# A change to a kernel

A Trainium2 kernel in Tile. Each change is traced through the code before it is run; then its result is given, and at the end why.

## The inputs

From the reference program:

~~~python
D_MODEL = 1024
BATCH = 1
SEQ = 256
DEPTH = 1
HEAD_DIM = 64
FOX_HEADS = 8
NSA_HEADS = 8
NSA_KV_HEADS = 2
CMP_BLOCK = 32
CMP_STRIDE = 16
CMP_HIDDEN = 256
SLC_BLOCK = 64
SLC_TOPK = 16
WINDOW = 512
Q_BLOCK = 128
N_GROUPS = 4
EXPERTS_PER_GROUP = 4
N_EXPERTS = N_GROUPS * EXPERTS_PER_GROUP
TOP_K_IN_GROUP = 2
D_EXPERT = 512
RMS_EPS = 1e-6
NEG_INF = -1e30
FORCE_SCORE = 1e4
FOX_W = FOX_HEADS * HEAD_DIM
NSA_W = NSA_HEADS * HEAD_DIM
NSA_KV_W = NSA_KV_HEADS * HEAD_DIM
IN_COLS = (FOX_W, FOX_W, FOX_W, FOX_HEADS,
           NSA_W, NSA_KV_W, NSA_KV_W, NSA_KV_W, NSA_KV_W, NSA_KV_W, NSA_KV_W, 3 * NSA_HEADS,
           D_MODEL, D_MODEL)
D_IN = sum(IN_COLS)
kernel_name = "hybrid_fox_nsa_hiermoe_block"
_drawn_inputs = setup_inputs
def setup_inputs(seed: int = 0) -> dict:
    key = jax.random.key(seed)
    ks = jax.random.split(key, 26)
    L = DEPTH
    def nrm(k, shape, scale):
        return jax.random.normal(k, shape, jnp.float32) * scale
    def gain(k, shape):
        return 1.0 + 0.02 * jax.random.normal(k, shape, jnp.float32)
    cmp_in = CMP_BLOCK * HEAD_DIM
    return {
        "x": nrm(ks[0], (BATCH, SEQ, D_MODEL), 1.0),
        "norm_mix_g": gain(ks[1], (L, D_MODEL)),
        "w_in": nrm(ks[2], (L, D_MODEL, D_IN), D_MODEL ** -0.5),
        "b_forget": jnp.linspace(1.0, 6.0, FOX_HEADS, dtype=jnp.float32)[None, :] + nrm(ks[3], (L, FOX_HEADS), 0.1),
        "fox_q_g": gain(ks[4], (L, HEAD_DIM)),
        "fox_k_g": gain(ks[5], (L, HEAD_DIM)),
        "nsa_q_g": gain(ks[6], (L, HEAD_DIM)),
        "nsa_k_g": gain(ks[7], (L, HEAD_DIM)),
        "cmp_k_w1": nrm(ks[8], (L, cmp_in, CMP_HIDDEN), cmp_in ** -0.5),
        "cmp_k_w2": nrm(ks[9], (L, CMP_HIDDEN, HEAD_DIM), CMP_HIDDEN ** -0.5),
        "cmp_k_pos": nrm(ks[10], (L, CMP_BLOCK, HEAD_DIM), 0.1),
        "cmp_v_w1": nrm(ks[11], (L, cmp_in, CMP_HIDDEN), cmp_in ** -0.5),
        "cmp_v_w2": nrm(ks[12], (L, CMP_HIDDEN, HEAD_DIM), CMP_HIDDEN ** -0.5),
        "cmp_v_pos": nrm(ks[13], (L, CMP_BLOCK, HEAD_DIM), 0.1),
        "w_fox_up": nrm(ks[14], (L, FOX_W, D_MODEL), FOX_W ** -0.5),
        "w_nsa_up": nrm(ks[15], (L, NSA_W, D_MODEL), NSA_W ** -0.5),
        "w_out": nrm(ks[16], (L, D_MODEL, D_MODEL), D_MODEL ** -0.5),
        "norm_ffn_g": gain(ks[17], (L, D_MODEL)),
        "w_group": nrm(ks[18], (L, D_MODEL, N_GROUPS), D_MODEL ** -0.5),
        "b_group": nrm(ks[19], (L, N_GROUPS), 0.01),
        "w_router": nrm(ks[20], (L, D_MODEL, N_EXPERTS), D_MODEL ** -0.5),
        "b_router": nrm(ks[21], (L, N_EXPERTS), 0.01),
        "w_gate": nrm(ks[22], (L, N_EXPERTS, D_MODEL, D_EXPERT), D_MODEL ** -0.5),
        "w_up": nrm(ks[23], (L, N_EXPERTS, D_MODEL, D_EXPERT), D_MODEL ** -0.5),
        "w_down": nrm(ks[24], (L, N_EXPERTS, D_EXPERT, D_MODEL), D_EXPERT ** -0.5),
    }
def setup_inputs(seed=0):
    import zlib
    import numpy as np
    out = dict(_drawn_inputs(seed))
    spreads = {}
    factors = {'norm_mix_g': 5.052,
     'fox_q_g': 8.0,
     'fox_k_g': 8.0,
     'nsa_q_g': 8.0,
     'nsa_k_g': 8.0,
     'cmp_k_pos': 5.161,
     'b_group': 46.36,
     'b_router': 55.927,
     'cmp_v_pos': 8.0,
     'norm_ffn_g': 8.0}
    for name, (base, spread) in spreads.items():
        noise = np.random.default_rng([zlib.crc32(name.encode()), seed]).standard_normal(out[name].shape)
        drawn = base * np.exp(spread * noise) if base else spread * noise
        out[name] = __import__('jax').numpy.asarray(drawn.astype(out[name].dtype))
    for name, factor in factors.items():
        out[name] = (out[name] * factor).astype(out[name].dtype)
    return out
~~~

## The kernel

This version passes the check below. Parts that the changes do not touch are left out, as marked.

~~~python
from contextlib import ExitStack
import concourse.bass as bass
import concourse.tile as tile
from concourse import mybir
from concourse.masks import make_identity
from concourse._compat import with_exitstack
F32 = mybir.dt.float32
F32R = mybir.dt.float32r
BF16 = mybir.dt.bfloat16
I32 = mybir.dt.int32
AF = mybir.ActivationFunctionType
ALU = mybir.AluOpType
# ... lines 13 to 16 left out
S = 256
D = 1024
# ... lines 19 to 23 left out
C_FQ, C_FK, C_FV, C_FF, C_NQ, C_KC, C_KW, C_GA, C_GB = 0, 512, 1024, 1536, 1544, 2056, 2568, 2848, 3872
@with_exitstack
def block_kernel(ctx, tc, a, out, dbg=None):
    nc = tc.nc
    V, A, G, T = nc.vector, nc.scalar, nc.gpsimd, nc.tensor
    stages = [ctx.enter_context(ExitStack()) for _ in range(7)]
    keep = ctx.enter_context(tc.tile_pool(name="keep", bufs=1))
    ps = ctx.enter_context(tc.tile_pool(name="ps", bufs=1, space=PSUM))
    names = {"o": ["o0"], "tp": ["tp0", "tp1"], "s": ["s0", "s1"], "z": ["z0", "z1", "z2"]}
    mws = [ctx.enter_context(tc.tile_pool(name="mw0", bufs=1, side="right"))]
# ... lines 34 to 40 left out
    wk = stages[1].enter_context(tc.tile_pool(name="wk", bufs=2, reuse_waits="tile"))
    def bank(shape, kind, dt=F32):
        tag = names[kind].pop(0)
        names[kind].append(tag)
# ... lines 45 to 54 left out
    g_mix, g_ffn = gT[:, 0:8], gT[:, 8:16]
# ... lines 56 to 60 left out
    def add_slots(pool, n):
        for _ in range(n):
            slots_.append((pool, f"m{len(slots_)}"))
    def load_expert(i):
        pr, m, c, e = i // 12, i // 4 % 3, i // 2 % 2, i % 2
        j, fine = i - sum(l < i for l in LATE), False
        if i in LATE:
            w = (wk, rt, lw)[LATE.index(i)].tile([128, 4, 512], F32, name="wl", tag=("gh", "yy", "wl")[LATE.index(i)])
        else:
# ... lines 70 to 72 left out
            if j < FINE:
                first.append(w)
        src = a[("w_gate", "w_up", "w_down")[m]][0, 2 * pr + e].rearrange("(k p) n -> p k n", p=128)
        src = src[:, c * 4:c * 4 + 4] if m < 2 else src[:, :, c * 512:c * 512 + 512]
        if i >= 90:
            rest.append((w, src))
# ... lines 79 to 87 left out
        tiles.setdefault((2 * pr + e, m), {})[c] = w
    def rsqrt(y, v, n, nm):
        u = at.tile([128, 32], F32, name="rs_u", bufs=2)
        P = v.shape[0]
        V.tensor_scalar(y.bitcast(I32), v.bitcast(I32), -0.5, float(0x5f3759df), op0=ALU.mult, op1=ALU.add)
        for _ in range(3):
            V.scalar_tensor_tensor(u[:P, :n], y, -0.5, y, op0=ALU.mult, op1=ALU.mult)
            V.tensor_tensor(u[:P, :n], u[:P, :n], v, op=ALU.mult)
            V.scalar_tensor_tensor(y, u[:P, :n], 1.5, y, op0=ALU.add, op1=ALU.mult)
    def rms_ops(r):
        v, y, u, v4, v16 = (r[:, i:i + 1] for i in range(5))
        nw = [lambda w=w: V.scalar_tensor_tensor(u, y, w, y, op0=ALU.mult, op1=ALU.mult) for w in (v, v4, v16)]
        ny = lambda: V.scalar_tensor_tensor(y, u, 3.0, y, op0=ALU.subtract, op1=ALU.mult)
# ... lines 101 to 103 left out
    def split(Ht, Lt, src, eng=None):
        A.activation(Ht, src, AF.Copy)
        (eng or V).tensor_tensor(Lt, src, Ht.bitcast(F32), op=ALU.subtract)
# ... lines 107 to 114 left out
    line = []
    done_ = {"load": 0, "hi": 0, "lo": 0, "half": 0}
    def next_of(what):
        i = done_[what]
        done_[what] += 1
        return line[i] if i < len(line) else None
    def load(n=1):
        for _ in range(n):
            P = next_of("load")
            if P:
                P["raw"] = raw_of()
                nc.sync.dma_start(out=P["raw"], in_=P["ap"])
    def hi():
        P = next_of("hi")
        if P:
            P["H"] = piece_of("wH")
            A.activation(P["H"], P["raw"], AF.Copy)
    def lo(eng=None):
        P = next_of("lo")
        if P:
            P["L"] = piece_of("wL")
            (eng or V).tensor_tensor(P["L"], P["raw"], P["H"].bitcast(F32), op=ALU.subtract)
    def go():
# ... lines 138 to 144 stand in the diff
            def f(t, P):
                if k0 == 0:
                    p.append(bank([128, 512], "z"))
                ts = slice(t * 128, t * 128 + 128)
                for k in (k0, k0 + 1):
                    T.matmul(p[t], hH[k // 4][:, k % 4, ts], P["H"][:, k - k0], start=(k == 0), stop=False)
                    T.matmul(p[t], hH[k // 4][:, k % 4, ts], P["L"][:, k - k0], start=False, stop=False)
                    T.matmul(p[t], hL[k // 4][:, k % 4, ts], P["H"][:, k - k0], start=False, stop=(k == 7))
# ... lines 153 to 155 left out
        for k0 in range(0, 8, 2):
            line.append({"ap": w_in[:, k0:k0 + 2, c0:c0 + 512], "mm": mm(k0)})
    def col_chunk(ap, K, rH, rL, done):
        p = []
        def mm(k0):
            def f(jj, P):
                if k0 == 0:
                    p.append(bank([128, 2, 256], "z"))
                for k in (k0, k0 + 1):
                    for j in (2 * jj, 2 * jj + 1):
                        o = p[jj][:, j % 2]
                        cs = slice(j * 128, j * 128 + 128)
                        T.matmul(o, P["H"][:, k - k0, cs], rH[k // 4][:, k % 4], start=(k == 0 and j % 2 == 0), stop=False, skip_group_check=True)
                        T.matmul(o, P["H"][:, k - k0, cs], rL[k // 4][:, k % 4], start=False, stop=False, skip_group_check=True)
                        T.matmul(o, P["L"][:, k - k0, cs], rH[k // 4][:, k % 4], start=False, stop=(k == K - 1), skip_group_check=True)
# ... lines 171 to 173 left out
        for k0 in range(0, K, 2):
            line.append({"ap": ap[:, k0:k0 + 2], "mm": mm(k0)})
    hH = [pool.tile([128, 4, S], F32R, name="hH", tag="hH") for pool in (act0, act)]
    hL = [pool.tile([128, 4, S], F32R, name="hL", tag="hL") for pool in (act0, act)]
# ... lines 178 to 188 left out
    with tc.manual_schedule():
# ... lines 190 to 192 left out
        WA = []
        for k in range(0, 8, 2):
            r = raw_of()
            Ht = piece_of("wH")
# ... lines 197 to 199 left out
            WA.append((Ht, r))
        rawB = []
        for i in range(2):
            r = spare[2 + i].rearrange("p a n -> p (a n)")[:, 0:1152].rearrange("p (k n) -> p k n", k=4)
            for c0, c1, c in ((C_KW, C_KW + 280, 0), (C_FF, C_FF + 8, 280)):
                nc.sync.dma_start(out=r[:, :, c:c + c1 - c0], in_=w_in[:, 4 * i:4 * i + 4, c0:c1])
            rawB.append(r)
        make_identity(nc, ident)
        G.iota(dist, pattern=[[-1, 256]], base=128, channel_multiplier=1, allow_small_or_imprecise_dtypes=True)
        dcmp = at.tile([128, 2, 16], F32, name="dcmp")
        G.iota(dcmp, pattern=[[128, 2], [-16, 16]], base=-31, channel_multiplier=1, allow_small_or_imprecise_dtypes=True)
        selv = at.tile([128, 8], F32, name="selv")
        for i in range(4):
            G.iota(selv[32 * i:32 * i + 32], pattern=[[-3, 8]], base=0, channel_multiplier=1, allow_small_or_imprecise_dtypes=True)
        hm = at.tile([128, 8], F32, name="hm")
        G.iota(hm, pattern=[[-16, 8]], base=0, channel_multiplier=1, allow_small_or_imprecise_dtypes=True)
        slot = keep.tile([128, CAP], F32, name="slot")
        G.iota(slot, pattern=[[1, CAP]], base=-1000, channel_multiplier=0, allow_small_or_imprecise_dtypes=True)
        pmc = at.tile([128, 128], F32, name="pmc")
        G.iota(pmc, pattern=[[1, 128]], base=0, channel_multiplier=-1, allow_small_or_imprecise_dtypes=True)
# ... lines 220 to 229 left out
        wr = keep.tile([128, 8, 20], F32, name="wr")
        nc.sync.dma_start(out=wr[:, :, 0:4], in_=a["w_group"][0].rearrange("(k p) n -> p k n", p=128))
        nc.sync.dma_start(out=wr[:, :, 4:20], in_=a["w_router"][0].rearrange("(k p) n -> p k n", p=128))
# ... lines 233 to 244 left out
        A.activation(gT, p[:, :16], AF.Copy)
# ... lines 246 to 251 left out
        def norm(src, k, ts):
            A.activation(hH[k // 4][:, k % 4, ts], src, AF.Copy, scale=g_mix[:, k:k + 1])
            V.scalar_tensor_tensor(hL[k // 4][:, k % 4, ts], src, g_mix[:, k:k + 1], hH[k // 4][:, k % 4, ts].bitcast(F32), op0=ALU.mult, op1=ALU.subtract)
        def mmA(k, t):
            (Ht, _), Lt = WA[k // 2], LA[k // 2]
            ts = slice(t * 128, t * 128 + 128)
            T.matmul(pA[t], hH[k // 4][:, k % 4, ts], Ht[:, k % 2], start=(k == 0), stop=False)
            T.matmul(pA[t], hH[k // 4][:, k % 4, ts], Lt[:, k % 2], start=False, stop=False)
            T.matmul(pA[t], hL[k // 4][:, k % 4, ts], Ht[:, k % 2], start=False, stop=(k == 7))
        LA = [piece_of("wL")]
        tl = [slice(t * 128, t * 128 + 128) for t in range(2)]
# ... lines 263 to 269 left out
        for k in range(2):
            norm(h1[k], k, tl[0])
            split(WA[0][0][:, k], LA[0][:, k], WA[0][1][:, k])
# ... lines 273 to 287 left out
        for k in range(2, 8, 2):
# ... lines 289 to 292 left out
            Ht, r = WA[k // 2]
# ... lines 294 to 320 left out
    V.tensor_scalar(cmask, dist, 0.0, BIG, op0=ALU.is_lt, op1=ALU.mult)
# ... lines 322 to 327 left out
    G.tensor_tensor(far, dist, cmask, op=ALU.add)
# ... lines 329 to 331 left out
    V.tensor_scalar(mcmp, dcmp, 0.0, BIG, op0=ALU.is_lt, op1=ALU.mult)
# ... lines 333 to 338 left out
    V.tensor_scalar(selt, selv, 2.5, None, op0=ALU.is_lt)
# ... lines 340 to 346 left out
    V.tensor_scalar(hmt, hm, 15.5, None, op0=ALU.is_lt)
    V.tensor_scalar(hm, hm, -0.5, None, op0=ALU.is_gt)
    V.tensor_tensor(hm, hm, hmt, op=ALU.mult)
    if FULL < CAP:
        V.memset(slot[:, FULL:], -1.0)
    before = keep.tile([128, 128], BF16, name="before")
    V.tensor_scalar(before, pmc, 0.0, None, op0=ALU.is_gt)
# ... lines 354 to 374 left out
    A.activation(rb, p, AF.Copy)
# ... lines 376 to 378 left out
    nqT = at.tile([128, 4, S], F32, name="nqT")
    fqT = at.tile([128, 4, S], F32, name="fqT", tag="e3")
    fkT = at.tile([128, 4, S], F32, name="fkT", tag="e2")
    v_f = at.tile([128, 2, 512], F32, name="v_f")
    tg = [late.tile([128, 8, S], F32, name=f"tg{i}") for i in range(2)]
    oA = [late.tile([128, 4, S], F32R, name=f"oA{i}") for i in range(2)]
    oB = [late.tile([128, 4, S], F32R, name=f"oB{i}") for i in range(2)]
    kSW = at.tile([128, 2, 2, 256], F32, name="kSW")
    order = [i for i in range(96) if i not in LATE]
    bg = []
    bg2 = []
    def spot(n=1):
        for _ in range(n):
            if bg or bg2:
                (bg or bg2).pop(0)()
    def qk_heads(qT, gain):
        st_ = {}
        def squares(t):
            st_["sq"] = wk.tile([128, 8, 64], F32, name="sqq", bufs=1)
# ... lines 398 to 400 left out
        def roots():
            ssf = st_["ss"].rearrange("p t h -> p (t h)")
            V.tensor_scalar(ssf, ssf, 1.0 / 64, EPS, op0=ALU.mult, op1=ALU.add)
            st_["rs"] = wk.tile([128, 2, 8], F32, name="qrs")
            rsqrt(st_["rs"].rearrange("p t h -> p (t h)"), ssf, 16, "q")
        def scaled(t):
            V.tensor_tensor(st_["raw"][t], st_["raw"][t], st_["rs"][:, t, :, None].to_broadcast([128, 8, 64]), op=ALU.mult)
        def turned(t):
# ... lines 409 to 411 left out
            A.activation(qT[:, :, t * 128:t * 128 + 128], p, AF.Copy, scale=gain)
        def done(t, p):
            if t == 0:
                st_["raw"] = [wk.tile([128, 8, 64], F32, name="qraw", bufs=2) for _ in range(2)]
                st_["ss"] = wk.tile([128, 16], F32, name="qss").rearrange("p (t h) -> p t h", t=2)
            A.activation(st_["raw"][t], p.rearrange("p (h d) -> p h d", h=8), AF.Copy, scale=rstd[:, t:t + 1])
            if t == 0:
                bg.append(lambda: squares(0))
            else:
                bg.extend([lambda: (sums(0), squares(1)), nothing, lambda: (sums(1), roots()), lambda: (scaled(0), scaled(1)), nothing,
                           lambda: turned(0), lambda: turned(1)])
        return done
    def nothing():
        pass
    def gate_done(i, hf):
        def done(jj, p):
            g_ = tg[i][:, 4 * hf + 2 * jj:4 * hf + 2 * jj + 2]
            V.tensor_tensor(g_, p, rb[:, None, :].to_broadcast([128, 2, S]), op=ALU.mult)
            bg.append(lambda: A.activation(g_, g_, AF.Tanh, scale=0.5))
        return done
    def fv_done(t, p):
        A.activation(v_f[:, t], p, AF.Copy, scale=rstd[:, t:t + 1])
    def gate_chunk(i, hf):
        c0 = (C_GA, C_GB)[i] + 512 * hf
        col_chunk(w_in[:, :, c0:c0 + 512], 8, hH, hL, gate_done(i, hf))
    def up_done(i, hf):
        def done(jj, p):
            c = slice(4 * hf + 2 * jj, 4 * hf + 2 * jj + 2)
            m = tg[i][:, c]
            V.scalar_tensor_tensor(m, m, 1.0, p, op0=ALU.add, op1=ALU.mult)
            if i == 0:
                V.tensor_tensor(m, m, tg[1][:, c], op=ALU.add)
                split(mixH[hf][:, 2 * jj:2 * jj + 2], mixL[hf][:, 2 * jj:2 * jj + 2], m)
        return done
    def nsa_unit(pr, b):
        g, vb = pr // 2, (v_s, v_w)[b]
        def scores(ps_):
            for t, c in ((0, slice(0, 128)), (1, slice(128, 384))):
                for i in (1, 0):
                    r = slice(64 * i, 64 * i + 64)
                    T.matmul(ps_[i][:, c], nqT[r, pr, t * 128:t * 128 + 128], kSW[r, b, g, 0:128 * (t + 1)], start=True, stop=True)
        return dict(scores=scores, more=[[alibi[:, 2 * pr + i, 128:256], alibi[:, 2 * pr + i]] for i in range(2)],
                    gate=ng[:, :, 2 * pr:2 * pr + 2, 1 + b].rearrange("p t h -> p h t"),
                    vs=[[vb[:, k, g * 64:g * 64 + 64] for k in range(2)]] * 2, first=b == 0, cmp=pr if b else None, out=oB if b else None, pr=pr)
    def fox_unit(pr):
        def scores(ps_):
            for t, c in ((0, slice(0, 128)), (1, slice(128, 384))):
                n, ts = 128 * (t + 1), slice(t * 128, t * 128 + 128)
                rs_ = [(i, slice(64 * i, 64 * i + 64), 2 * pr + i) for i in (1, 0)]
                for i, r, h in rs_:
                    T.matmul(ps_[i][:, c], sel[r, 0, h:h + 1].to_broadcast([64, 128]), pbf[r, 0:n], start=True, stop=False)
                    T.matmul(ps_[i][:, c], pbf[r, ts], sel[r, 1, h:h + 1].to_broadcast([64, n]), start=False, stop=False)
                for i, r, h in rs_:
                    T.matmul(ps_[i][:, c], fqT[r, pr, ts], fkT[r, pr, 0:n], start=False, stop=True)
        return dict(scores=scores, more=[[cmask[:, 128:256], cmask]] * 2, gate=None,
                    vs=[[v_f[:, k, (2 * pr + i) * 64:(2 * pr + i) * 64 + 64] for k in range(2)] for i in range(2)], first=True, cmp=None, out=oA, pr=pr)
    cols = (slice(0, 128), slice(128, 384))
    obank = [None]
    def u_scores(u):
        ps_ = [bank([128, 512], "s") for i in range(2)]
        u["scores"](ps_)
        u["mx"] = wk.tile([128, 2, 2], F32, name="mx", bufs=4)
        u["sm"] = wk.tile([128, 2, 2], F32, name="sm", bufs=4)
        u["sc"] = [wk.tile([128, 384], F32, name="sc", bufs=4) for i in range(2)]
# ... lines 476 to 483 left out
    def u_norm(u):
        V.reciprocal(u["sm"], u["sm"])
        if u["gate"] is not None:
# ... lines 487 to 491 left out
    def u_turn(u):
        u["PT"] = []
        for i in range(2):
            p = bank([128, 384], "tp")
            for j in range(3):
                T.transpose(p[:, 128 * j:128 * j + 128], u["sc"][i][:, 128 * j:128 * j + 128], ident)
            PT = wk.tile([128, 384], F32, name="PT", bufs=4)
            A.activation(PT, p, AF.Copy)
            u["PT"].append(PT)
    def u_av(u):
# ... lines 502 to 518 stand in the diff
    row_chunk(C_FK, qk_heads(fkT, gk_fox))
    row_chunk(C_FV, fv_done)
    gate_chunk(0, 1)
    gate_chunk(1, 0)
    gate_chunk(1, 1)
    for i, nm, oX in ((1, "w_nsa_up", oB), (0, "w_fox_up", oA)):
# ... lines 525 to 530 stand in the diff
        w1t[j] = []
        for kv in range(2):
            r = spare[(4, 1)[j // 2 % 2]][:, kv].rearrange("p (h j f) -> p h j f", h=2, j=2)
            for hf in range(2):
                nc.sync.dma_start(out=r[:, hf], in_=w1[kv][:, j:j + 2, hf])
            w1t[j].append(r)
    with tc.manual_schedule():
        load(2)
        load_w1(0)
        load(2)
        load_w1(2)
        pB = [bank([128, 512], "z") for t in range(2)]
        WB = []
        def splitB(i):
            Ht, Lt = piece_of("wH"), piece_of("wL")
# ... lines 546 to 554 stand in the diff
                    T.matmul(pB[t][:, :288], hL[k // 4][:, k % 4, ts], Hk, start=False, stop=(k == 7))
        cT = spare[2][:, 0].rearrange("p (a k) -> p a k", a=4)
        blkT = spare[3][:, 0].rearrange("p (v j g n) -> p v j g n", v=2, j=16, g=2)
        kdup = spare[2][:, 1].rearrange("p (a e d) -> p a e d", a=8, e=2)
        krf = kraw.rearrange("p b t g d -> p (b t g) d")
        kssf = kss.rearrange("p b t g -> p (b t g)")
        krs = at.tile([128, 8], F32, name="krs")
        sqk = wk.tile([128, 8, 64], F32, name="sqq", bufs=1)
# ... lines 563 to 568 left out
        def blocks(kv):
            for e in range(2):
                r = slice(64 * e, 64 * e + 64)
# ... lines 572 to 574 left out
                V.tensor_tensor(dst, src, posT[r, kv][:, None, None, :].to_broadcast([64, 2, 15, 16]), op=ALU.add)
# ... lines 576 to 589 left out
        hi()
        mmB(2)
        for i in range(2):
            A.activation(cT[:, 2 * i:2 * i + 2], pc[i], AF.Copy)
        hi()
        lo()
        V.memset(blkT[:, :, :, :, 15:16], 0.0)
        mmB(3)
        hi()
        blocks(0)
        lo()
        for t in range(2):
            p, rs1 = pB[t], rstd[:, t:t + 1]
            A.activation(kraw[:, 1, t], p[:, 0:128].rearrange("p (g d) -> p g d", g=2), AF.Copy, scale=rs1)
            A.activation(v_w[:, t], p[:, 128:256], AF.Copy, scale=rs1)
            A.activation(ngate[:, t], p[:, 256:280], AF.Exp, scale=nrstd[:, t:t + 1])
            V.scalar_tensor_tensor(ffr[:, t], p[:, 280:288], rs1, bfo, op0=ALU.mult, op1=ALU.add)
        fe = wk.tile([128, 16], F32, name="fe", bufs=1)
        gjunk = wk.tile([128, 1], F32, name="gjunk", bufs=1)
        fu = wk.tile([128, 16], F32, name="fu", bufs=1)
# ... lines 610 to 612 left out
        def kk_turn(b):
# ... lines 614 to 617 left out
            A.activation(kSW[:, b], p.rearrange("p g t k -> p g (t k)"), AF.Copy, scale=gk_nsa)
        def half_a(*fs):
            go()
            lo()
            load()
            for f in fs:
                f()
        def half_b(*fs):
            go()
            hi()
            for f in fs:
                f()
        def k_sums():
            V.tensor_reduce(kssf, sqk, axis=AX.X, op=ALU.add)
            V.tensor_scalar(kssf, kssf, 1.0 / 64, EPS, op0=ALU.mult, op1=ALU.add)
        def k_scaled():
            for i in range(2):
                V.tensor_tensor(kdup[:, :, i], krf, krs[:, :, None].to_broadcast([128, 8, 64]), op=ALU.mult)
        def f_table():
            V.tensor_scalar(fu, fe, 1.0, None, op0=ALU.add)
            A.activation(fl, fu, AF.Ln)
            A.activation(gjunk, fl[:, 0:1], AF.Exp)
        def gates_():
            V.tensor_scalar(ngate, ngate, 1.0, None, op0=ALU.add)
# ... lines 642 to 649 stand in the diff
        load_w1(6)
        half_a(k_scaled)
        half_b(gates_)
        kk_turn(0)
        half_a(spot)
        kk_turn(1)
        half_b(spot)
        mlp(4)
        half_a(spot, spot)
        mlp(6)
        hb = wk.tile([64, 256], F32, name="hb", tag="PT", bufs=4)
        A.activation(hb, ph[64:128, 0:256], AF.Copy)
        hs = wk.tile([64, 256], F32, name="hs", tag="PT", bufs=4)
        ge = wk.tile([64, 256], F32, name="ge", tag="PT", bufs=4)
# ... lines 664 to 670 left out
        half_a(spot)
        half_b(spot, spot, lambda: V.scalar_tensor_tensor(ge, ge, 1.0, hs, op0=ALU.add, op1=ALU.mult))
        hT = wk.tile([128, 2, 64], F32, name="hT", bufs=1)
        hTv = at.tile([128, 2, 2, 4, 16], F32, name="hTv")
        pw = {}
        def g_turn():
# ... lines 677 to 680 left out
            V.tensor_copy(hTv, hT[:, :, 32:64].rearrange("p f (g n) -> p f g n", g=2)[:, :, :, None, :].to_broadcast([128, 2, 2, 4, 16]))
        def c_in():
# ... lines 683 to 689 left out
        kcst = wk.tile([32, 2], F32, name="kcst", bufs=1)
        kcn = wk.tile([32, 2, 64], F32, name="kcn", bufs=1)
        kcT = at.tile([128, 32], F32, name="kcT")
        scT = wk.tile([128, 2, 256], F32, name="sqq", bufs=1)
        s_c = at.tile([128, 2, 8, 16], F32, name="s_c", tag="hTv")
        scf = s_c.rearrange("p t h n -> p (t h) n")
        mc = wk.tile([128, 16], F32, name="mc", bufs=1)
        pcT = at.tile([128, S], F32, name="pcT", tag="dist")
        cum = wk.tile([128, 2, 8], F32, name="cum", bufs=1)
        cpart = at.tile([128, 2, 2, 64], BF16, name="cpart")
        pbf = at.tile([128, S], BF16, name="pbf")
        ks_ = wk.tile([32, 64], F32, name="kcs", bufs=1)
        def c_root():
            V.tensor_scalar(kcst[:, 0:1], kcst[:, 0:1], 1.0 / 64, EPS, op0=ALU.mult, op1=ALU.add)
            rsqrt(kcst[:, 1:2], kcst[:, 0:1], 1, "kc")
            V.tensor_scalar(kcn, pw[0][0:32, None, 0:64].to_broadcast([32, 2, 64]), kcst[:, 1:2], None, op0=ALU.mult)
            V.tensor_tensor(vblk, pw[0][:, None, 64:128].to_broadcast([128, 8, 64]), hm[:, :, None].to_broadcast([128, 8, 64]), op=ALU.mult)
        def c_turn():
# ... lines 708 to 710 left out
        def c_scores():
            p = bank([128, 2, 256], "tp")
            for qd in range(2):
                for i in (1, 0, 3, 2):
                    h = 4 * qd + i
                    r = slice(64 * (h % 2), 64 * (h % 2) + 64)
                    T.matmul(p[32 * i:32 * i + 32, qd], kcT[r], nqT[r, h // 2], start=True, stop=True, tile_position=(64 * (h % 2), 32 * i))
            A.activation(scT, p, AF.Copy)
        def c_bias():
# ... lines 720 to 725 left out
        def c_exp():
            V.tensor_reduce(mc, scf, axis=AX.X, op=ALU.min)
            V.tensor_tensor(scf, scf, mc[:, :, None].to_broadcast([128, 16, 16]), op=ALU.subtract)
            A.activation(scf, scf, AF.Exp, scale=-1.0)
        def c_norm():
# ... lines 731 to 734 left out
            V.tensor_tensor(mct, mct, anyv[:, :, None].to_broadcast([128, 2, 8]), op=ALU.mult)
            V.tensor_tensor(scf, scf, mc[:, :, None].to_broadcast([128, 16, 16]), op=ALU.mult)
        def c_out():
# ... lines 738 to 741 left out
        def f_log():
            V.scalar_tensor_tensor(fu, fu, -1.0, fe, op0=ALU.add, op1=ALU.subtract)
            V.tensor_tensor(fu, fl, fu, op=ALU.subtract)
            V.scalar_tensor_tensor(fl, ff2, 0.0, fu, op0=ALU.min, op1=ALU.subtract)
        def f_sum():
# ... lines 747 to 752 left out
            for i in range(3):
                dk = cpart[:, :, 0, i:24:3]
                V.tensor_copy(dk, cum)
                V.tensor_scalar(cpart[:, :, 0, 32 + i:56:3], dk, -1.0, None, op0=ALU.mult)
                if i < 2:
                    V.tensor_tensor(cum, cum, dk, op=ALU.subtract)
            V.tensor_copy(cpart[:, :, 1], cpart[:, :, 0])
        def f_turn():
            pb = bank([128, 2, 128], "tp", BF16)
# ... lines 762 to 768 stand in the diff
        units = [nsa_unit(pr, b) for pr in range(4) for b in range(2)] + [fox_unit(pr) for pr in range(4)]
# ... lines 770 to 775 stand in the diff
                u_scores(u)
            go()
            if u:
                u_exps(u)
# ... lines 780 to 785 stand in the diff
            if v:
                u_av(v)
# ... lines 788 to 794 stand in the diff
            load()
            if 3 <= n < 3 + NS[0]:
                load_expert(order[EARLY])
                EARLY += 1
            go()
            spot()
            hi()
        assert len(bg) < 3 and not bg2, (len(bg), len(bg2))
        stages[1].close()
        mws.append(ctx.enter_context(tc.tile_pool(name="mw1", bufs=1, side="right", reuse_waits="tile")))
        add_slots(mws[1], NS[1])
        mixH = [pool.tile([128, 4, S], F32R, name="mixH", tag="hH") for pool in (act0, act)]
        mixL = [pool.tile([128, 4, S], F32R, name="mixL", tag="hL") for pool in (act0, act)]
        for i in range(8):
            go()
            lo()
            load()
            spot()
            go()
            hi()
            spot()
# ... lines 816 to 822 stand in the diff
    A.activation(root, root, AF.Sqrt)
    stages[2].close()
# ... lines 825 to 831 stand in the diff
    xTt = rt.tile([128, 2, 8, 128], F32, name="xT", tag="yy")
    xT = [xTt[:, t] for t in range(2)]
    xH = [rt.tile([128, D], F32R, name="xH0")]
    xL = [rt.tile([128, D], F32R, name="xL0")]
    ssq = small_([128, 2, 4], "ssq")
    rs = small_([128, 2, 8], "rs")
# ... lines 838 to 845 left out
    def onehot(d, t, e0, n):
        V.tensor_tensor(d[:, t].rearrange("p (e c) -> p e c", e=n), slot[:, None, :].to_broadcast([128, n, CAP]),
                        rank[t][:, e0:e0 + n, None].to_broadcast([128, n, CAP]), op=ALU.is_equal)
    def route_ops(t):
        l5, b = lg[:, t].rearrange("p (g e) -> p g e", e=4), beat[:, t]
        bf = b.rearrange("p g i j -> p g (i j)")
        def block(i, j, op):
            S2 = [128, 5, 2, 2]
            return lambda: V.tensor_tensor(b[:, :, i:i + 2, j:j + 2], l5[:, :, None, j:j + 2].to_broadcast(S2),
                                           l5[:, :, i:i + 2, None].to_broadcast(S2), op=op)
# ... lines 856 to 858 left out
        return [lambda: V.scalar_tensor_tensor(lg[:, t], ros[t][:, 0:20], rs[:, t, 1:2], brt, op0=ALU.mult, op1=ALU.add),
# ... lines 860 to 862 left out
                lambda: V.scalar_tensor_tensor(Cm[:, t], cnt[:, t, 4:20].rearrange("p (g e) -> p g e", e=4), 1.5,
                                               ohg[:, t, :, None].to_broadcast([128, 4, 4]), op0=ALU.is_lt, op1=ALU.mult)]
    def flip4(t, c):
        p = bank([128, 4, 128], "tp")
        for j in range(4):
            T.transpose(p[:, j], xm[t][:, (4 * c + j) * 128:(4 * c + j) * 128 + 128], ident)
        return p
    def flip2(i):
        p = bank([128, 2, 128], "tp")
        for j in range(2):
            T.transpose(p[:, j], xm[1][:, (2 * i + j) * 128:(2 * i + j) * 128 + 128], ident)
        A.activation(xT[1][:, 2 * i:2 * i + 2], p, AF.Copy)
    def logits(t, k0, k1):
        for k in range(k0, k1):
            T.matmul(ros[t][:, 0:20], xT[t][:, k], wr[:, k], start=(k == 0), stop=(k == 7))
    def square(t, c0, c1, i):
        A.activation(junk[:, c0 % 512:c0 % 512 + c1 - c0], xm[t][:, c0:c1], AF.Square, accum_out=ssq[:, t, i:i + 1])
    py = [bank([128, 512], "s") for t in range(2)]
    pz = [bank([128, 512], "z") for i in range(3)]
    def zpart(t, c0, c1):
        return pz[0][:, c0:c1] if t == 0 else pz[1 + c0 // 256][:, c0 % 256:c0 % 256 + c1 - c0]
# ... lines 884 to 890 stand in the diff
        mws.append(ctx.enter_context(tc.tile_pool(name=f"mw{i}", bufs=1, side="right", reuse_waits="tile")))
        add_slots(mws[i], NS[i])
    def piece(i, c):
        r = raw_of()
        nc.sync.dma_start(out=r, in_=wo[:, 2 * i:2 * i + 2, 512 * c:512 * c + 512])
# ... lines 896 to 916 stand in the diff
        for t in range(2):
            mm(i, 0, t)
    for t in range(2):
        evac(t, 0, 512)
    for i in (2, 3):
        piece(i, 1)
# ... lines 923 to 928 left out
    lw_ = ctx.enter_context(ExitStack())
    lw = lw_.enter_context(tc.tile_pool(name="lw", bufs=1, side="right", reuse_waits="tile"))
    p = flip4(0, 0)
    A.activation(xT[0][:, 0:4], p, AF.Copy)
    p = flip4(1, 0)
    A.activation(xT[1][:, 0:4], p, AF.Copy)
# ... lines 935 to 941 stand in the diff
    evac(0, 512, 1024)
    square(0, 512, 1024, 1)
    for t in range(2):
        V.tensor_scalar(rs[:, t, 5:6], ssq[:, t, 0:1], 1.0 / D, EPS, op0=ALU.mult, op1=ALU.add)
    mm(2, 1, 1, 0, 256)
    mm(3, 1, 1, 0, 256)
    p = flip4(0, 1)
    mm(2, 1, 1, 256, 512)
    A.activation(xT[0][:, 4:8], p, AF.Copy)
    logits(0, 4, 8)
    mm(3, 1, 1, 256, 512)
    evac(1, 512, 768)
# ... lines 954 to 960 stand in the diff
    load_expert(LATE[2])
    with tc.manual_schedule():
        def root_ops(t, i):
            v, y, u, q = (rs[:, t, j:j + 1] for j in range(4))
            return [lambda: A.activation(q, ssq[:, t, i:i + 1], AF.Sqrt, scale=1.0 / D, bias=rs[:, t, 5:6]),
                    lambda: V.reciprocal(y, q),
                    lambda: V.scalar_tensor_tensor(u, y, v, y, op0=ALU.mult, op1=ALU.mult),
                    lambda: V.scalar_tensor_tensor(y, u, 3.0, y, op0=ALU.subtract, op1=ALU.mult)]
# ... lines 969 to 989 left out
        act = ctx.enter_context(tc.tile_pool(name="act2", bufs=1, reuse_waits="tile"))
        wk = ctx.enter_context(tc.tile_pool(name="wk2", bufs=1, reuse_waits="tile"))
        for i in LATE[:2]:
            load_expert(i)
        slots_.append((keep, "x"))
# ... lines 995 to 1002 stand in the diff
        keep_warm(8)
        Sr = wk.tile([128, 2, 4 * CAP], F32R, name="one4")
# ... lines 1005 to 1010 stand in the diff
        def gmm(i, t):
            ks = parts[i][0]
            for j, k in enumerate(ks):
                cs = slice(k * 128, k * 128 + 128)
                T.matmul(gp[i][:, j], xH[t][:, cs], Sr[:, t], start=(t == 0 and j == 0), stop=False, skip_group_check=True)
                T.matmul(gp[i][:, j], xL[t][:, cs], Sr[:, t], start=False, stop=(t == 1), skip_group_check=True)
# ... lines 1017 to 1030 left out
        for i, (ks, _) in enumerate(parts):
            gmm(i, 1)
            for j, k in enumerate(ks):
                if i % 2 == 0:
                    V.tensor_scalar(xg[:, k], gp[i][:, j], g_ffn[:, k:k + 1], None, op0=ALU.mult)
                else:
                    A.activation(xg[:, k], gp[i][:, j], AF.Copy, scale=g_ffn[:, k:k + 1])
# ... lines 1038 to 1050 left out
    V.tensor_reduce(gm, gl, axis=AX.X, op=ALU.max)
# ... lines 1052 to 1055 left out
    V.tensor_reduce(most, pc_, axis=AX.X, op=ALU.max)
# ... lines 1057 to 1059 left out
    V.tensor_tensor(ge_, gl, gm[:, :, None].to_broadcast(B4), op=ALU.subtract)
    A.activation(ge_, ge_, AF.Exp)
    esel = small_(B5, "esel")
    V.tensor_tensor(esel, el, ohg[:, :, :, None].to_broadcast(B5), op=ALU.mult)
# ... lines 1064 to 1066 left out
    V.tensor_reduce(em, ein, axis=AX.X, op=ALU.max)
    V.tensor_tensor(ein, ein, em[:, :, None].to_broadcast(B4), op=ALU.subtract)
# ... lines 1069 to 1073 left out
    V.tensor_tensor(cw5, Cm, ein[:, :, None, :].to_broadcast(B5), op=ALU.mult)
# ... lines 1075 to 1077 left out
    V.tensor_reduce(gs, ge_, axis=AX.X, op=ALU.add)
    V.tensor_tensor(ws, ws, gs, op=ALU.mult)
    V.reciprocal(ws, ws)
    V.tensor_tensor(cw[:, :, 0:16], cw[:, :, 0:16], ws[:, :, None].to_broadcast([128, 2, 16]), op=ALU.mult)
# ... lines 1082 to 1085 left out
    for i in range(3):
        V.tensor_copy(cb3[:, :, :, i], cres)
        if i < 2:
            V.tensor_tensor(cres, cres, cb3[:, :, :, i], op=ALU.subtract)
    nxt = [sum(NS) + 1]
    acc = [bank([128, 512], nm) for nm in ("o", "s", "s", "z")]
    names["z"].pop()
    acc = [acc[0:2], acc[2:4]]
    def gather(q):
        xg = wk.tile([128, 8, 256], F32, name="xg")
        Sr = (wk, wk1[0])[q % 2].tile([128, 2, 4 * CAP], F32R, name="one4")
        for t in range(2):
            onehot(Sr, t, 4 * q, 4)
        for k in range(0, 8, 2):
            p = bank([128, 2, 256], "tp")
            for j in range(2):
                cs = slice((k + j) * 128, (k + j) * 128 + 128)
                for i, (X, t) in enumerate(((xH, 0), (xL, 0), (xH, 1), (xL, 1))):
                    T.matmul(p[:, j], X[t][:, cs], Sr[:, t], start=(i == 0), stop=(i == 3))
            V.tensor_tensor(xg[:, k:k + 2], p, g_ffn[:, k:k + 2, None].to_broadcast([128, 2, 256]), op=ALU.mult)
        return xg
    def slots(pr):
        Sb = wk.tile([128, 2, 2 * CAP], BF16, name="one2")
        for t in range(2):
            onehot(Sb, t, 2 * pr, 2)
        p = bank([128, 9], "tp")
        for i, cc in enumerate((2 * pr, 2 * pr + 1, 16)):
            for t in range(2):
                T.matmul(p[:, 3 * i:3 * i + 3], Sb[:, t], cb3[:, t, cc], start=(t == 0), stop=(t == 1))
        c = wk.tile([128, 3], F32, name="csl")
        j6 = wk.tile([128, 6], F32, name="j6")
# ... lines 1117 to 1137 left out
    def scatter(yHL, ST, c0, n, first=False, stop=False):
# ... lines 1139 to 1148 left out
    def down(pr, f, p, c0, n=512, both=(0, 1)):
# ... lines 1150 to 1152 left out
    def expert_pair(pr, pend):
# ... lines 1154 to 1157 left out
        A.activation(sg, pg, AF.Silu, scale=c[:, 1:2])
# ... lines 1159 to 1162 left out
        for c0 in (0, 512) if pend else ():
# ... lines 1164 to 1176 left out
        for c0 in (0, 512):
# ... lines 1178 to 1185 left out
        if pr == 0:
            lw_.close()
            wk1.append(ctx.enter_context(tc.tile_pool(name="wk3", bufs=1, side="right", reuse_waits="tile")))
# ... lines 1189 to 1195 left out
        A.activation(sg, pg, AF.Silu, scale=c[:, 1:2])
# ... lines 1197 to 1218 left out
        def leave(t, c0, n, more=None, eng=None):
# ... lines 1220 to 1254 left out
    for pr in range(7):
# ... lines 1256 to 1326 left out
~~~

## The check

Each version is built for the chip and then run in the instruction-level simulator with its race detector on. The run must end, and the outputs must be finite and agree with the reference within bounds. A version can fail by a data race, a semaphore race, a deadlock, NaN or inf, wrong values, a read of memory that it has not written, or a refusal by the build. The simulator fills memory that was never written with NaN and refuses most reads of bytes that still belong to an earlier tile. Tile gives a tile its slot at its first write; tiles of one tag take their slots in the order in which the code first writes them, while other ready work may be reordered; a deadlock over slots is found when the kernel is built.

## Change 1, to the kernel above

~~~diff
--- before.py
+++ after.py
@@ -138,7 +138,8 @@
         i = done_["half"]
         done_["half"] += 1
         if i < 2 * len(line):
-            line[i // 2]["mm"](i % 2, line[i // 2])
+            P = line[i // 2]
+            P["mm"](i % 2, P)
     def row_chunk(c0, done):
         p = []
         def mm(k0):
@@ -502,17 +503,20 @@
         if u["first"]:
             obank[0] = bank([128, 256], "o")
         o, last = obank[0], u["out"] is not None
+        u["o"] = o
         for k, c, cs in ((0, slice(0, 256), slice(0, 256)), (1, slice(256, 384), slice(128, 256))):
             for i in (1, 0):
                 T.matmul(o[64 * i:64 * i + 64, cs], u["vs"][i][k], u["PT"][i][:, c], start=(u["first"] and k == 0),
                          stop=(last and k == 1 and u["cmp"] is None), tile_position=(0, 64 * i), skip_group_check=True)
+    def u_out(u):
+        if u["out"] is None:
+            return
+        o = u["o"]
         if u["cmp"] is not None:
             T.matmul(o, vblk[:, 2 * u["pr"]:2 * u["pr"] + 2].rearrange("p a d -> p (a d)"), pcT, start=False, stop=True, skip_group_check=True)
-    def u_out(u):
-        if u["out"] is not None:
-            ob = wk.tile([128, S], F32, name="ob")
-            A.activation(ob, obank[0], AF.Copy)
-            split(u["out"][0][:, u["pr"]], u["out"][1][:, u["pr"]], ob)
+        ob = wk.tile([128, S], F32, name="ob")
+        A.activation(ob, o, AF.Copy)
+        split(u["out"][0][:, u["pr"]], u["out"][1][:, u["pr"]], ob)
     row_chunk(C_NQ, qk_heads(nqT, gq_nsa))
     row_chunk(C_FQ, qk_heads(fqT, gq_fox))
     gate_chunk(0, 0)
@@ -525,6 +529,11 @@
         for hf in range(2):
             wu = a[nm][0].rearrange("(k p) n -> p k n", p=128)
             col_chunk(wu[:, :, 512 * hf:512 * hf + 512], 4, oX[0:1], oX[1:2], up_done(i, hf))
+    wo = a["w_out"][0].rearrange("(k p) n -> p k n", p=128)
+    WO = {}
+    for i, c in ((0, 0), (1, 0), (0, 1), (1, 1)):
+        WO[i, c] = {"ap": wo[:, 2 * i:2 * i + 2, 512 * c:512 * c + 512]}
+        line.append(WO[i, c])
     w1 = [a[nm][0].rearrange("(h j p) f -> p j h f", p=128, h=2) for nm in ("cmp_k_w1", "cmp_v_w1")]
     w1t = {}
     def load_w1(j):
@@ -546,9 +555,9 @@
             split(Ht[:, :, :288], Lt[:, :, :288], rawB[i // 2][:, i % 2 * 2:i % 2 * 2 + 2])
             WB.append((Ht, Lt))
         def mmB(i):
-            for k in (2 * i, 2 * i + 1):
-                Hk, Lk = (w[:, k % 2, :288] for w in WB[i])
-                for t in range(2):
+            for t in range(2):
+                for k in (2 * i, 2 * i + 1):
+                    Hk, Lk = (w[:, k % 2, :288] for w in WB[i])
                     ts = slice(t * 128, t * 128 + 128)
                     T.matmul(pB[t][:, :288], hH[k // 4][:, k % 4, ts], Hk, start=(k == 0), stop=False)
                     T.matmul(pB[t][:, :288], hH[k // 4][:, k % 4, ts], Lk, start=False, stop=False)
@@ -642,8 +651,8 @@
             V.reciprocal(ngate, ngate)
         half_a(lambda: blocks(1))
         half_b(lambda: A.activation(sqk, krf, AF.Square), lambda: A.activation(fe, fe, AF.Exp))
+        half_a(k_sums)
         mlp(0)
-        half_a(k_sums)
         half_b(lambda: rsqrt(krs, kssf, 8, "k"), f_table)
         mlp(2)
         load_w1(4)
@@ -762,7 +771,7 @@
             for t in range(2):
                 T.transpose(pb[:, t], cpart[:, t].rearrange("p a c -> p (a c)"), identb)
             V.tensor_copy(pbf, pb.rearrange("p t k -> p (t k)"))
-        bg[:] = [g_turn, c_in, c_root, c_turn, c_scores, c_bias, c_exp, c_norm, c_out] + bg
+        bg[:] = [g_turn, c_in, c_root, nothing, c_turn, c_scores, c_bias, c_exp, c_norm, nothing, c_out] + bg
         bg2.extend([f_log, f_sum, nothing, f_turn])
         EARLY = 0
         add_slots(mws[0], NS[0])
@@ -770,6 +779,7 @@
         for n in range(len(units) + 1):
             u = units[n] if n < len(units) else None
             v = units[n - 1] if n else None
+            w = units[n - 2] if n > 1 else None
             if v:
                 u_turn(v)
             if u:
@@ -780,6 +790,8 @@
             spot()
             lo()
             load()
+            if w and w["cmp"] is not None:
+                u_out(w)
             go()
             spot()
             hi()
@@ -788,7 +800,7 @@
             go()
             if u:
                 u_norm(u)
-            if v:
+            if v and v["cmp"] is None:
                 u_out(v)
             spot()
             lo()
@@ -816,7 +828,7 @@
             if i < NS[1]:
                 load_expert(order[EARLY])
                 EARLY += 1
-        G.tensor_tensor(wr, wr, g_ffn[:, :, None].to_broadcast([128, 8, 20]), op=ALU.mult)
+        V.tensor_tensor(wr, wr, g_ffn[:, :, None].to_broadcast([128, 8, 20]), op=ALU.mult)
         G.tensor_scalar(wr, wr, -0.5, None, op0=ALU.mult)
     root = late.tile([128, 1], F32, name="root")
     A.activation(root, tg[1][:, 7, 0:1], AF.Square)
@@ -825,7 +837,6 @@
     mws.append(ctx.enter_context(tc.tile_pool(name="mw2", bufs=1, side="right", reuse_waits="tile")))
     add_slots(mws[2], NS[2])
     rt = ctx.enter_context(tc.tile_pool(name="rt", bufs=1, side="right", reuse_waits="tile"))
-    wo = a["w_out"][0].rearrange("(k p) n -> p k n", p=128)
     xm = x_sb
     def small_(shape, nm, dt=F32):
         return rt.tile(shape, dt, name=nm)
@@ -884,7 +895,6 @@
     def evac(t, c0, c1):
         src = zpart(t, c0 - 512, c1 - 512) if c0 >= 512 else py[t]
         V.scalar_tensor_tensor(xm[t][:, c0:c1], src, 0.5, x_sb[t][:, c0:c1], op0=ALU.mult, op1=ALU.add)
-    WO = {}
     def more_slots(i, *ended):
         for j in ended:
             stages[j].close()
@@ -896,21 +906,22 @@
         Ht = piece_of("wH")
         Lt = piece_of("wL")
         split(Ht, Lt, r)
-        WO[i, c] = Ht, Lt
+        WO[i, c] = {"H": Ht, "L": Lt}
     def mm(i, c, t, c0=0, c1=512):
         if c and t == 1 and c1 - c0 > 256:
             return mm(i, c, t, 0, 256), mm(i, c, t, 256, 512)
         for k in (2 * i, 2 * i + 1):
-            Hk, Lk = (w[:, k % 2, c0:c1] for w in WO[i, c])
+            Hk, Lk = (WO[i, c][w][:, k % 2, c0:c1] for w in "HL")
             ts = slice(t * 128, t * 128 + 128)
             o = zpart(t, c0, c1) if c else py[t]
             T.matmul(o, mixH[k // 4][:, k % 4, ts], Hk, start=(k == 0), stop=False, skip_group_check=True)
             T.matmul(o, mixH[k // 4][:, k % 4, ts], Lk, start=False, stop=False, skip_group_check=True)
             T.matmul(o, mixL[k // 4][:, k % 4, ts], Hk, start=False, stop=(k == 7), skip_group_check=True)
     for i, c in ((0, 0), (1, 0), (0, 1), (1, 1)):
-        piece(i, c)
         for t in range(2):
             mm(i, c, t)
+        lo()
+        hi()
     more_slots(3, 6)
     for i in (2, 3):
         piece(i, 0)
@@ -935,7 +946,7 @@
     for t in range(2):
         square(t, 0, 512, 0)
     A.activation(xH[0][:, 0:512], xm[0][:, 0:512], AF.Copy)
-    G.tensor_tensor(xL[0][:, 0:512], xm[0][:, 0:512], xH[0][:, 0:512].bitcast(F32), op=ALU.subtract)
+    V.tensor_tensor(xL[0][:, 0:512], xm[0][:, 0:512], xH[0][:, 0:512].bitcast(F32), op=ALU.subtract)
     mm(2, 1, 0)
     mm(3, 1, 0)
     logits(0, 0, 4)
@@ -954,7 +965,7 @@
     square(1, 512, 768, 1)
     flip2(2)
     A.activation(xH[0][:, 512:], xm[0][:, 512:], AF.Copy)
-    G.tensor_tensor(xL[0][:, 512:], xm[0][:, 512:], xH[0][:, 512:].bitcast(F32), op=ALU.subtract)
+    V.tensor_tensor(xL[0][:, 512:], xm[0][:, 512:], xH[0][:, 512:].bitcast(F32), op=ALU.subtract)
     V.scalar_tensor_tensor(rs[:, 0, 0:1], ssq[:, 0, 1:2], 1.0 / D, rs[:, 0, 5:6], op0=ALU.mult, op1=ALU.add)
     for i in range(EARLY, sum(NS)):
         load_expert(order[i])
@@ -995,8 +1006,6 @@
         xH.append(act.tile([128, D], F32R, name="xH1"))
         xL.append(act.tile([128, D], F32R, name="xL1"))
         A.activation(xH[1], xm[1], AF.Copy)
-        for c in (slice(0, 512), slice(512, 1024)):
-            G.tensor_tensor(xL[1][:, c], xm[1][:, c], xH[1][:, c].bitcast(F32), op=ALU.subtract)
         load_expert(order[sum(NS)])
         logits(1, 6, 8)
         T.matmul(ros[0][:, 20:36], before, Cb[:, 0], start=True, stop=True)
@@ -1005,6 +1014,8 @@
         r1[0]()
         onehot(Sr, 0, 0, 4)
         run(*r1[1:])
+        for c in (slice(0, 512), slice(512, 1024)):
+            V.tensor_tensor(xL[1][:, c], xm[1][:, c], xH[1][:, c].bitcast(F32), op=ALU.subtract)
         xg = wk.tile([128, 8, 256], F32, name="xg")
         parts = [((0,), "s"), ((1,), "tp"), ((2, 3), "tp"), ((4, 5), "z"), ((6, 7), "z")]
         gp = [bank([128, len(ks), 256], nm) for ks, nm in parts]
~~~

### Trace

1. The diff, in order.
 - `go`: names `P`; same call.
 - `u_av`/`u_out`: the compressed-branch matmul (`vblk`, `pcT`, bank `o0`) moves from `u_av` to `u_out`, which now reads `u["o"]`.
 - `line`: gains four `w_out` pieces, which have `ap` but no `mm`; `wo` and `WO` move up.
 - `mmB`: swaps the `t` and `k` loops. `half_a(k_sums)` now precedes `mlp(0)`.
 - `bg`: gains two `nothing` entries (9 to 11 in the list).
 - Unit loop: `w = units[n - 2]`; units with `cmp` leave one trip later.
 - Several Pool operations (`wr`, `xL`) go to Vector.
 - `mm`/`piece` use dicts "H" and "L"; pieces (0,0), (1,0), (0,1), (1,1) come from `line`; `lo()`, `hi()` follow each. The `xL[1]` subtraction moves after `run(*r1[1:])`.

2. Could the delayed `u_out` lose bank `o0`? Units 1, 3, 5, 7 have `cmp`. Unit 1 runs `u_av` at n=2 and `u_out` at n=3, before `u_av(unit 2)`, whose `first` calls `bank(..., "o")`. The last is unit 7: out at n=9, ahead of unit 8's `u_av`. `u["o"]` is set in `u_av` every time. Unit 1 shares unit 0's bank through `obank[0]`, as intended. The moved matmul has `start=False` over columns whose bits the group's matmuls set, so it adds. This place holds.

3. Are `pcT` and `vblk` ready? A trip has four `spot()` calls: after `u_exps`, after the second `go`, after `u_out(v)`, and near the end. `c_out`, now the 11th entry, is popped third at n=2. The matmul comes at n=3. Ready.

4. Does `go` reach a piece without `mm`? `line` had 8 chunks of 4 pieces and 4 chunks of 2: 40, so 80 halves. Unit loop: 13 trips of 4, 52. Tail: 8 trips of 2, 16. Before the loop 11 halves are printed, and the a/b alternation has one `half_b` missing inside left-out lines 664 to 670: 12. The sum is 80, and the tail's 16 are exactly the eight up-projection pieces, which fits. The left-out line keeps this from being strict; nothing printed calls an 81st.

5. Loads: 4 + 6 + 26 + 8 = 44, all four new pieces. Printed `hi` calls: 3 + 6 + 26 + 8 = 43; `lo`: 2 + 6 + 26 + 8 = 42. So (0,0) and (1,0) own both halves at the first `mm`; the `lo()` and `hi()` in that loop produce the remaining L42, H43, L43 before `mm(0,1)` and `mm(1,1)`. The lead of 3 H and 2 L pieces matches the steady state, so the rings see no greater depth on the printed counts.

6. The swapped `mmB` keeps k ascending for each bank with `start=(k == 0)`. The two banks are separate. `k_sums` reads `sqk`, written in the preceding `half_b`; its move before `mlp(0)` is sound. The moves to Vector have SBUF operands only, legal there. `xL[1]` is still written before `gmm(i, 1)`; its loop variable `c` is not read afterwards in the printed part.

7. Now the queue itself: do the two extra `nothing` entries push a needed entry behind its reader? `spot` pops `(bg or bg2)`, so `bg2` advances only while `bg` is empty. `bg2` holds `f_log, f_sum, nothing, f_turn`, and `f_turn` holds `V.tensor_copy(pbf, ...)`, the write of `pbf`. Its reader is `fox_unit`'s `scores`: `pbf[r, 0:n]` and `pbf[r, ts]`. Units 0 to 7 are NSA, so unit 8 is the first reader, in `u_scores(u)` at n=8, before any `spot()` of that trip. Pops available by then: 8 × 4 = 32.

8. Entries queued ahead. NQ's eight must be popped before the loop because `u_scores(unit 0)` reads `nqT`, so leftover is at best 0. A `qk_heads` chunk pushes 1 + 7 = 8. With 12 halves done before the loop:
 - FQ (pieces 4 to 7) finishes at halves 14 and 15, n=0: 8 entries.
 - gate (0,0) (pieces 8 to 11) at halves 22 and 23, n=2: 2 entries.
 - FK (pieces 12 to 15) at halves 30 and 31, n=4: 8 entries.
 - FV pushes none; the next gate ends at n=8, in the later halves.

9. Backlog of `bg` after each trip:
 - n=0: 11 + 8 − 4 = 15.
 - n=1: 11.
 - n=2: 11 + 2 − 4 = 9.
 - n=3: 5.
 - n=4: two pops leave 3, push 1, pop, push 7, pop: 9. Never empty, so no `bg2` entry has slipped in.
 - n=5: 5.
 - n=6: 1.
 - n=7: the last `bg` entry, then `f_log`, `f_sum`, `nothing`.
 `f_turn` is therefore pop 33, at n=8's first `spot()`, after `u_scores(units[8])`.

10. Does that count fit the passing code? With 9 entries the total is 9 + 8 + 2 + 8 + 4 = 31, so `f_turn` was pop 31, the third at n=7, one pop to spare. Two fillers turn the spare into a shortfall of one. A hidden extra half before the loop would not help: FQ's pushes need half 14, so 14 halves still leave them inside the loop, and pushes do not add pops. The four spots of a trip are all printed or in the diff.

11. Could dependency tracking repair it? The order traced by the code puts the fox matmuls' read of `pbf` ahead of its only write. A read traced first has no writer to wait on; the later `tensor_copy` would be the one to wait. `pbf` is a fresh tile tagged by its own name, with no earlier write under it. The matmuls for unit 8 thus read bytes that nobody has filled under that name. The final `assert` does not catch it: by n=12 `bg2` is empty and at most the last gate entries remain.

12. Weighing: the bank hand-over, the piece pipeline and the Vector moves close. The `pbf` read is fixed by the code order, on every schedule, and is met at the first fox unit. NaN scores would only follow from that read. The forecast is a read of never-written memory, with a build refusal of the unwritten tile as the lesser alternative.

Verdict before the run: it reads memory that it has not written, or goes out of bounds (chance of passing: 7 in 100).

### Result

The version read memory that it had not written, or went out of bounds.

~~~text
RuntimeError: Attempt to read data for sbuf tensor pbf_798 (id: 145) accessed memory that's uninitialized
~~~

## Trying a fix

Steps 9 to 11 found this fault: `pbf_798` is the `pbf` of unit 8's score matmuls, whose writer `f_turn` is pop 33 against 32 available. A repair must bring it forward by one; dropping the `nothing` in `bg2` does so and keeps both new fillers.

~~~diff
--- before.py
+++ after.py
@@ -773,5 +773,5 @@
             V.tensor_copy(pbf, pb.rearrange("p t k -> p (t k)"))
         bg[:] = [g_turn, c_in, c_root, nothing, c_turn, c_scores, c_bias, c_exp, c_norm, nothing, c_out] + bg
-        bg2.extend([f_log, f_sum, nothing, f_turn])
+        bg2.extend([f_log, f_sum, f_turn])
         EARLY = 0
         add_slots(mws[0], NS[0])
~~~

The total becomes 11 + 8 + 2 + 8 + 3 = 32, so `f_turn` runs at the last `spot()` of n=7, ahead of `u_scores(units[8])`. No pop is left to spare, and the count assumes no NQ entry is left over when the loop starts. The transposes now follow `f_sum` one `spot()` later, and still wait for `cpart`. A later fault, in the `w_out` pieces for instance, may still be hidden. Chance of passing: 84 in 100.

The patched version passed the check.

The pass confirms that the `pbf` order was the fault; the patched version was not run on a chip. The patch cures it by moving the write ahead of its reader. It gives up the older filler between `f_sum` and `f_turn`, while all of the change's own hunks stay. No pop is spare by the printed count, so another `bg` entry queued before unit 8 would bring the fault back. The other hunks passed together, and none was tested alone.

## Why change 1 failed

The deciding rule comes from the code's order: a queue drained a fixed number of entries per trip protects a reader only while the writer's pop falls before it. In the passing kernel the count was 27 + 4 = 31, the third pop of n=7, so one spare pop was all that protected the fox scores. A chip would be harmed too: by that order the matmuls take whatever bytes lie in SBUF into unit 8's scores (not run).

The trace in hindsight. Steps 7 to 9 decided the case and hold on a recount. Step 5 calls its `hi` count printed, but only five `half_b` calls are printed; the sixth is the one that step 4 infers inside left-out lines. Step 4's twelve halves before the loop and step 8's empty leftover rest partly on left-out lines; any leftover would only delay `f_turn` further. Step 3 takes `c_out` to be the last write of `pcT`, also left out. The failing run settles step 12's lesser alternative: the build did not refuse, the read itself was reported. It does not settle the bank hand-over at later trips or the `w_out` piece pipeline, which that run need not have finished; the patched version passes with both untouched.

To carry over. When entries, even empty fillers, are added to a queue drained a fixed number per trip, recount the pop at which each entry behind them runs, in that queue or in one served after it, and compare it with the trip and position of the first reader of what it writes.
